# A change to a kernel

A Trainium2 kernel in raw Bass. Each change is traced through the code before it is run; then its result is given, and at the end why.

## The inputs

From the reference program:

~~~python
D_MODEL = 1024
BATCH = 1
SEQ = 256
DEPTH = 2
CHUNK = 64
Q_BLOCK = 128
HEAD_DIM = 64
RMS_EPS = 1e-6
A_HEADS = 4
A_V_DIM = 2 * HEAD_DIM
B_HEADS = 8
IDX_HEADS = 4
IDX_DIM = HEAD_DIM
TOPK_MAX = 256
C_HEADS = D_MODEL // HEAD_DIM
C_LEFT_CHUNKS = 8
C_BAND = (C_LEFT_CHUNKS + 1) * CHUNK
C_REL_CLIP = 128
T5_BUCKETS = 32
T5_MAX_DIST = 1024
T5_HEADS = A_HEADS + B_HEADS
N_GROUPS = 4
EXPERTS_PER_GROUP = 8
N_EXPERTS = N_GROUPS * EXPERTS_PER_GROUP
EXPERT_TOPK = 2
D_EXPERT = D_MODEL // 2
N_EVEN = (DEPTH + 1) // 2
N_ODD = DEPTH // 2
AB_WIDTHS = (A_HEADS * 2 * HEAD_DIM, A_HEADS * 2 * HEAD_DIM, A_HEADS * A_V_DIM,
             B_HEADS * HEAD_DIM, HEAD_DIM, HEAD_DIM, IDX_HEADS * IDX_DIM, IDX_DIM, IDX_HEADS)
AB_SPLITS = tuple(sum(AB_WIDTHS[:i + 1]) for i in range(len(AB_WIDTHS) - 1))
AB_IN = sum(AB_WIDTHS)
AB_OUT = A_HEADS * A_V_DIM + B_HEADS * HEAD_DIM
NEG = -1e30
kernel_name = "hybrid_chunk_causal_diff_dsa_band_hmoe"
def setup_inputs(seed: int = 0) -> dict:
    key = jax.random.key(seed)
    ks = jax.random.split(key, 20)
    f32 = jnp.float32
    def nrm(k, shape, fan_in):
        return jax.random.normal(k, shape, f32) * (fan_in ** -0.5)
    def gain(k, shape):
        return 1.0 + 0.02 * jax.random.normal(k, shape, f32)
    return {
        "x": jax.random.normal(ks[0], (BATCH, SEQ, D_MODEL), f32),
        "t5_bias": 0.2 * jax.random.normal(ks[1], (T5_BUCKETS, T5_HEADS), f32),
        "ln_mix": gain(ks[2], (DEPTH, D_MODEL)),
        "ln_ffn": gain(ks[3], (DEPTH, D_MODEL)),
        "ln_final": gain(ks[4], (D_MODEL,)),
        "ab_w_in": nrm(ks[5], (N_EVEN, D_MODEL, AB_IN), D_MODEL),
        "ab_w_out": nrm(ks[6], (N_EVEN, AB_OUT, D_MODEL), AB_OUT),
        "diff_lambda": 0.1 * jax.random.normal(ks[7], (N_EVEN, 4, HEAD_DIM), f32),
        "diff_subln": gain(ks[8], (N_EVEN, A_V_DIM)),
        "c_w_in": nrm(ks[9], (N_ODD, D_MODEL, 3 * C_HEADS * HEAD_DIM), D_MODEL),
        "c_w_out": nrm(ks[10], (N_ODD, C_HEADS * HEAD_DIM, D_MODEL), C_HEADS * HEAD_DIM),
        "c_rel_bias": 0.2 * jax.random.normal(ks[11], (N_ODD, 2 * C_REL_CLIP + 1, C_HEADS), f32),
        "moe_w_rg": nrm(ks[12], (DEPTH, D_MODEL, N_GROUPS), D_MODEL),
        "moe_b_rg": 0.01 * jax.random.normal(ks[13], (DEPTH, N_GROUPS), f32),
        "moe_w_re": nrm(ks[14], (DEPTH, D_MODEL, N_EXPERTS), D_MODEL),
        "moe_b_re": 0.01 * jax.random.normal(ks[15], (DEPTH, N_EXPERTS), f32),
        "moe_w_gate": nrm(ks[16], (DEPTH, N_EXPERTS, D_MODEL, D_EXPERT), D_MODEL),
        "moe_w_up": nrm(ks[17], (DEPTH, N_EXPERTS, D_MODEL, D_EXPERT), D_MODEL),
        "moe_w_down": nrm(ks[18], (DEPTH, N_EXPERTS, D_EXPERT, D_MODEL), D_EXPERT),
    }
def setup_inputs(seed=0):
    import zlib
    import numpy as np
    out = dict(_drawn_inputs(seed))
    spreads = {}
    factors = {'ln_final': 2.867, 'moe_b_rg': 7.136, 'moe_b_re': 2.922}
    for name, (base, spread) in spreads.items():
        noise = np.random.default_rng([zlib.crc32(name.encode()), seed]).standard_normal(out[name].shape)
        drawn = base * np.exp(spread * noise) if base else spread * noise
        out[name] = __import__('jax').numpy.asarray(drawn.astype(out[name].dtype))
    for name, factor in factors.items():
        out[name] = (out[name] * factor).astype(out[name].dtype)
    return out
~~~

## The kernel

This version passes the check below. Parts that the changes do not touch are left out, as marked.

~~~python
from contextlib import ExitStack
import numpy as np
import concourse.bass as bass
from concourse import mybir
FP32 = mybir.dt.float32
INT32 = mybir.dt.int32
ALU = mybir.AluOpType
ACT = mybir.ActivationFunctionType
AX = mybir.AxisListType
P = 128
SEQ, D, DEPTH = 256, 1024, 2
NT = SEQ // P
NK = D // P
CHUNK = 64
EPS = 1e-6
A_HEADS, B_HEADS, C_HEADS, IDX_HEADS, HD = 4, 8, 16, 4, 64
A_V = 2 * HD
TOPK = SEQ // 4
SCALE = HD ** -0.5
BUCKETS = 32
NEG = -1e30
GONE = -3e38
LAM_INIT = 0.8 - 0.6 * 1.0
GROUPS, PER_GROUP, TOP_EXPERTS = 4, 8, 2
EXPERTS = GROUPS * PER_GROUP
F = D // 2
NF = F // P
ROUTES = GROUPS + EXPERTS
CW = 256
AB_IN = 2500
A_CHUNKS = -(-AB_IN // CW)
C_CHUNKS = 3 * D // CW
IN_CHUNKS = (A_CHUNKS, C_CHUNKS)
IN_WIDTH = (AB_IN, 3 * D)
SLOT_W = NK * CW
OUT_CHUNKS = D * NK // SLOT_W
KPC = NK // OUT_CHUNKS
AT_ONCE = 2
SLOTS = P // AT_ONCE
PAIRS = EXPERTS // AT_ONCE
MAX_PASSES = SEQ // SLOTS
PEELED = 2
LAST = 3
PICKED = SEQ * TOP_EXPERTS
UP_CHUNKS = 4
KPU = NK // UP_CHUNKS
CHUNKS = 2 * UP_CHUNKS + NF
BL = SEQ + P - 1
BW = BL + 1
PICKS = NT * AT_ONCE
UNITS = 16
ATT = 3
FLUSH = 4
PLACES = CHUNKS + OUT_CHUNKS
IN_BIAS = C_HEADS * SEQ // SLOT_W
SPARE = 2
ONCE = 1 + IN_BIAS + 1 + SPARE
ROUND = PLACES // (PLACES - CHUNKS)
def once(i, c):
    return c - OUT_CHUNKS if i == 1 and 0 <= c - OUT_CHUNKS < ONCE else None
def place_of(i, c):
    return (i * CHUNKS + c - (ONCE if (i, c) >= (1, OUT_CHUNKS) else 0)) % PLACES
def signal_of(i, c):
    p = place_of(i, c)
    return p if i < 2 else p - p % 2
def loads(layer, i, c):
    p = signal_of(i, c)
    mixer = p < IN_CHUNKS[layer] or p >= CHUNKS
    return mixer + sum(once(*n) is None and signal_of(*n) == p and (n[0] < 2 or place_of(*n) == p) for n in
                       [divmod(m, CHUNKS) for m in range(i * CHUNKS + c + 1)])
def left_at(p):
    return ROUND * CHUNKS - 1 - max(m for m in range(ROUND * CHUNKS) if once(*divmod(m, CHUNKS)) is None
                                    and place_of(*divmod(m, CHUNKS)) == p)
def used_before(i, c):
    p = place_of(i, c)
    return 1 + max(m for m in range(i * CHUNKS + c) if once(*divmod(m, CHUNKS)) is None and place_of(*divmod(m, CHUNKS)) == p)
def unit_of(layer, u):
    g, qt, j = u // 4, u // 2 % 2, u % 2
    kind = "c" if layer else ("b", "b", "a", "a")[g]
    return kind, 2 * (g if layer else g % 2) + j, qt, P * (qt + 1)
ORDER = ([8, 9, 6, 7, 0, 2, 4, 1, 3, 5], [8, 0, 4, 1, 5, 9, 2, 6, 10, 3, 7, 11])
BY_DVE = ([8, 9, 1, 3], [4, 1, 9, 6, 3, 11])
STEP_AFTER = ([(0, 3), (2, 1), (2, 3), (4, 0), (4, 1), (4, 3), (1, 0), (1, 1), (1, 3), (3, 0), (3, 1), (3, 3),
               (5, 0), (5, 1), (5, 3)],
              [(1, 1), (1, 3), (5, 1), (5, 3), (2, 1), (2, 3), (6, 1), (6, 3), (3, 0), (3, 2), (7, 0), (7, 3),
               (11, 0), (11, 1), (11, 3)])
SPREAD_AFTER = (6, 0)
INDEX_AFTER = {(6, 1): 0, (6, 2): 1, (6, 3): 2, (7, 0): 3}
def events(layer):
    out, step = [], 0
    for pos, c in enumerate(ORDER[layer]):
        for quarter in range(4):
            out.append(("tile", pos, quarter))
            if quarter == 3:
                out.append(("copy", pos, None))
            if layer == 0:
                if (c, quarter) == SPREAD_AFTER:
                    out.append(("spread", None, None))
                if (c, quarter) in INDEX_AFTER:
                    out.append(("index", INDEX_AFTER[c, quarter], None))
            if (c, quarter) in STEP_AFTER[layer]:
                out.append(("step", step, None))
                step += 1
    return out + [("step", n, None) for n in range(step, UNITS + FLUSH)]
OUT_ORDER = ([4, 5, 6, 7, 0, 1, 2, 3], [0, 1, 2, 3, 4, 5, 6, 7])
EARLY = 4
OUT_BANK = (6, 7, 4, 5)
GATHER_BANK = ((0, 1, 2, 3), (6, 7, 4, 5))
PER_BANK = 2
AREA = SLOTS * (AT_ONCE + 1)
COPIES = AT_ONCE * NT
FIRST_COPIES = NK // PER_BANK * COPIES
Y_BANK = (0, 1, 4, 5)
def output_due(n):
    return n >= FLUSH and (n - FLUSH) % 2 == 1
def by_dve(layer, pos):
    return ORDER[layer][pos] in BY_DVE[layer]
def copies(layer, pos):
    return sum(by_dve(layer, n) == by_dve(layer, pos) for n in range(pos + 1))
def build(nc, x, x_turned, gain0, t5, ln_mix, ln_ffn, ln_final, ab_in, ab_out, lam, subln, c_in, c_out, rel,
          w_rg, b_rg, w_re, b_re, w_gate, w_up, w_down, consts, hot_t5, hot_rel, out):
    ctx = ExitStack()
    with ctx:
        def sb(name, shape, dt=FP32):
            return ctx.enter_context(nc.sbuf_tensor(name, shape, dt))
        def sem(name):
            return ctx.enter_context(nc.semaphore(name))
        def per_layer(name):
            return [sem(f"{name}{l}") for l in range(DEPTH)]
        places = sb("places", [P, PLACES, SLOT_W])
        spare_places = sb("spare_places", [P, SPARE, SLOT_W])
        h = sb("h", [P, NT, D])
# ... lines 133 to 135 left out
        gain_att = sb("gain_att", [P, D + ATT * 2 * SEQ])
# ... lines 137 to 142 left out
        PS = ctx.enter_context(nc.psum_tensor("PS", [P, 8, 512], FP32))
        bounce = nc.dram_tensor("bounce", [DEPTH, C_HEADS, BW], FP32, kind="Internal")
        wo = places[:, CHUNKS:PLACES, :].rearrange("p c (k n) -> p c k n", n=D)
        xn = acts[:, 0:NT * D].rearrange("p (t n) -> p t n", t=NT)
        xT = acts[:, NT * D:2 * NT * D].rearrange("p (k n) -> p k n", k=NK)
# ... lines 148 to 153 left out
        before = kon[:, 2 * P:3 * P]
        ones = kon[:, 3 * P:4 * P]
        def at(base, *shape):
            n = int(np.prod(shape))
            ap = mix[:, base:base + n]
            if len(shape) == 2:
                ap = ap.rearrange("p (a b) -> p a b", b=shape[1])
            if len(shape) == 3:
                ap = ap.rearrange("p (a b c) -> p a b c", b=shape[1], c=shape[2])
            return ap
# ... lines 164 to 220 left out
        def place(p):
            return places[:, p, :]
        def whole(i, c):
            n = once(i, c)
            if n is None:
                return place(place_of(i, c))
            if n <= IN_BIAS:
                return raw[:, (n - 1) * SLOT_W:n * SLOT_W]
            if n == IN_BIAS + 1:
                return gain_att[:, 0:SLOT_W]
            return spare_places[:, n - IN_BIAS - 2, :]
        def slot(i, c, e):
            w = SLOT_W // AT_ONCE
            return at((5120, 1536)[e], w) if once(i, c) == 0 else whole(i, c)[:, e * w:(e + 1) * w]
        s_x, s_kon, s_half = [sem(f"x_in{t}") for t in range(NT)], sem("consts_in"), sem("half_set")
        s_tab, s_lamin = sem("tables_in"), sem("lambda_in")
# ... lines 237 to 241 left out
        s_gain, s_ss, s_ms, s_rs, s_xn = sem("gain_in"), sem("squares"), sem("mean_sq"), sem("rstd"), sem("normed")
        s_turn, s_td, s_ta = sem("turned"), sem("turned_dve"), sem("turned_act")
        s_place = [[sem(f"loaded{l}_{p}") for p in range(PLACES)] for l in range(DEPTH)]
        s_once = [sem(f"once_{n}") for n in range(ONCE)]
        s_proj, s_pa, s_pd = per_layer("projected"), per_layer("proj_act"), per_layer("proj_dve")
        s_is, s_ir, s_drop = sem("index_scores"), sem("index_relu"), sem("selection")
# ... lines 248 to 256 left out
        s_go = per_layer("routed")
        s_used = per_layer("chunks_used")
        s_now, s_pk, s_pw = per_layer("columns_copied"), sem("picked"), per_layer("pick_weighted")
        s_wt, s_base = sem("weights_known"), sem("bases_known")
# ... lines 261 to 268 left out
        def raw_rows(l, heads):
            return bass.AP(bounce, l * C_HEADS * BW, [[1, P], [BW, heads], [1, SEQ]])
        block = ctx.enter_context(nc.Block())
        def proj_dst(l, c):
            if l == 0:
                return [qkA[:, 0:2], qkA[:, 2:4], qkA[:, 4:6], qkA[:, 6:8], vA[:, :, 0:CW], vA[:, :, CW:2 * CW],
                        qB[:, 0:2], qB[:, 2:4], kqi[:, 0:2], kqi[:, 2:4]][c]
            return qkC[:, 2 * c:2 * c + 2] if c < 8 else vC[:, :, (c - 8) * CW:(c - 7) * CW]
        @block.sync
        def _(sp):
            def first_loads():
                rows = place(0).rearrange("p (k n) -> p k n", n=CW)
                for half in range(2):
                    ks = slice(half * NK // 2, (half + 1) * NK // 2)
                    sp.dma_start(x_raw[:, ks], x_turned[:, ks]).then_inc(s_xt[half], 16)
                    sp.dma_start(rows[:, ks], in_v[0][ORDER[0][0], :, ks]).then_inc(s_half0 if half else s_place[0][0], 16)
                for t in range(NT):
                    sp.dma_start(h[:, t, :], x[0, t * P:(t + 1) * P, :]).then_inc(s_x[t], 16)
                w_in(0, 1)
                sp.dma_start(kon[:, :], consts).then_inc(s_kon, 16)
                w_in(0, 2)
                w_in(0, 3)
            def w_in(l, pos):
                c = ORDER[l][pos]
                n = min(CW, IN_WIDTH[l] - c * CW)
                dst = place(pos).rearrange("p (k n) -> p k n", n=CW)[:, :, 0:n]
                sp.dma_start(dst, in_v[l][c, :, :, 0:n]).then_inc(s_place[l][pos], 16)
            def first_small():
                sp.dma_start(lamb, lam[0:1].broadcast_to((P, 4, HD))).then_inc(s_lamin, 16)
                sp.dma_start(sublnb, subln[0:1].broadcast_to((P, A_V))).then_inc(s_lamin, 16)
            def router_in(l):
                if l == 0:
                    for k in range(DEPTH):
                        sp.dma_start(br[:, k, 0:GROUPS], b_rg[k:k + 1].broadcast_to((P, GROUPS))).then_inc(s_br, 16)
                        sp.dma_start(br[:, k, GROUPS:ROUTES], b_re[k:k + 1].broadcast_to((P, EXPERTS))).then_inc(s_br, 16)
                sp.dma_start(wr[:, :, 0:GROUPS], w_rg[l].rearrange("(k p) g -> p k g", k=NK)).then_inc(s_wr[l], 16)
                sp.dma_start(wr[:, :, GROUPS:ROUTES], w_re[l].rearrange("(k p) g -> p k g", k=NK)).then_inc(s_wr[l], 16)
            def w_out(l, c):
                sp.dma_start(wo[:, c], out_v[l][c]).then_inc(s_place[l][CHUNKS + c], 16)
            def block_of(c):
                if c < 2 * UP_CHUNKS:
                    return (w_gate, c) if c < UP_CHUNKS else (w_up, c - UP_CHUNKS)
                return w_down, c - 2 * UP_CHUNKS
            def chunk(l, pair, i, c):
                n = once(i, c)
                signal = s_place[l][place_of(i, c)] if n is None else s_once[n]
                src, j = block_of(c)
                if n == 0:
                    w = SLOT_W // AT_ONCE
                    for e in range(AT_ONCE):
                        sp.dma_start(slot(i, c, e), src[l, pair, j // 2, :, j % 2, e * w:(e + 1) * w]).then_inc(signal, 16)
                    return
                sp.dma_start(whole(i, c), src[l, bass.ds(pair, 1), j // 2, :, j % 2].rearrange("o p n -> p (o n)")).then_inc(signal, 16)
            def two_chunks(l, pair, i, c):
                src, j = block_of(c)
                p = place_of(i, c)
                dst = places[:, p:p + 2, :].rearrange("p c n -> p (c n)")
                sp.dma_start(dst, src[l, bass.ds(pair, 1), j // 2].rearrange("o p c n -> p (o c n)")).then_inc(s_place[l][p], 16)
            for l in range(DEPTH):
                if l == 0:
                    first_loads()
                    first_small()
                    sp.wait_ge(s_vecsb, 2)
                    sp.dma_start(bounce.ap()[0, 0:A_HEADS + B_HEADS], rows_t5).then_inc(s_vecout, 16)
                    sp.dma_start(bounce.ap()[1], rows_rel).then_inc(s_vecout, 16)
                    sp.wait_ge(s_vecout, 32)
                    sp.dma_start(bias[:, 0:A_HEADS + B_HEADS, :], raw_rows(0, A_HEADS + B_HEADS)).then_inc(s_z[0], 16)
                for c in range(0 if l else 4, IN_CHUNKS[l]):
                    if l:
                        sp.wait_ge(s_used[0], trips * CHUNKS - left_at(c))
                    w_in(l, c)
                if l:
                    sp.dma_start(bias[:, :, :], raw_rows(1, C_HEADS)).then_inc(s_z[1], 16)
                router_in(l)
                for c in range(OUT_CHUNKS):
                    if l:
                        sp.wait_ge(s_used[0], trips * CHUNKS - left_at(CHUNKS + c))
                    w_out(l, c)
                for c in range(CHUNKS):
                    if c < IN_CHUNKS[l]:
                        sp.wait_ge(s_proj[l], c + 1)
                    chunk(l, 0, 0, c)
                for c in range(OUT_CHUNKS + ONCE - SPARE, OUT_CHUNKS + ONCE):
                    chunk(l, 1, 1, c)
                sp.wait_ge(s_lo, UNITS * l + UNITS)
                if l == 0:
                    sp.wait_ge(s_ssa, 3 * 4)
                for c in range(OUT_CHUNKS + 1, OUT_CHUNKS + 1 + IN_BIAS):
                    chunk(l, 1, 1, c)
                for m in range(OUT_CHUNKS):
                    sp.wait_ge(s_od[l], 3 + m + 1)
                    chunk(l, 1, 1, m)
                sp.wait_ge(s_xn, 5 * l + 3)
                chunk(l, 1, 1, OUT_CHUNKS + 1 + IN_BIAS)
                sp.wait_ge(s_ss, 2 * (2 * l + 1) + 2)
                chunk(l, 1, 1, OUT_CHUNKS)
                for c in range(OUT_CHUNKS + ONCE, CHUNKS):
                    sp.wait_ge(s_used[l], used_before(1, c))
                    chunk(l, 1, 1, c)
                for i in range(2, ROUND):
                    for c in range(0, CHUNKS, 2):
                        sp.wait_ge(s_used[l], used_before(i, c + 1))
                        two_chunks(l, i, i, c)
                sp.wait_ge(s_go[l], 1)
                trips = sp.snap(sp.value_load(more_passes[0:1, 0:1], min_val=0, max_val=MAX_PASSES - 1) * PAIRS + PAIRS)
                with sp.Fori(0, trips // ROUND - 1) as g:
                    for i in range(ROUND, 2 * ROUND):
                        for c in range(0, CHUNKS, 2):
                            sp.wait_ge(s_used[l], g * (ROUND * CHUNKS) + used_before(i, c + 1))
                            two_chunks(l, (g * ROUND + i) % PAIRS, i, c)
            for q in range(2 * NT):
                t, cols = q // 2, slice(q % 2 * D // 2, (q % 2 + 1) * D // 2)
                sp.wait_ge(s_xn, DEPTH * 5 - 2 + q + 1)
                sp.dma_start(out[0, t * P:(t + 1) * P, cols], xn[:, t, cols]).then_inc(s_final, 16)
            sp.wait_ge(s_final, 16 * 2 * NT)
        @block.gpsimd
        def _(pool):
            pool.memset(half, -0.5).then_inc(s_half, 1)
            def rstd_of(n, t):
                pool.wait_ge(s_ss, 2 * n + t + 1)
                pool.tensor_scalar(rstd[:, t:t + 1], ss[:, t:t + 1], 1.0 / D, EPS, ALU.mult, ALU.add).then_inc(s_ms, 1)
                pool.wait_ge(s_ms, 2 * n + t + 1)
                pool.tensor_tensor(rstd[:, t:t + 1], rstd[:, t:t + 1], half[:, 0:1], ALU.pow).then_inc(s_rs, 1)
            def carry_waits(site):
                pool.tensor_tensor(spare[:, site:site + 1], half[:, 0:1], half[:, 0:1], ALU.mult)
            pool.wait_ge(s_half, 1)
            for t in range(NT):
                rstd_of(0, t)
            for l in range(DEPTH):
                if l == 0:
                    for n in range(4):
                        cols = slice(2 * n, 2 * n + 2)
                        pool.wait_ge(s_ssa, 3 * n + 3)
                        pool.tensor_scalar(rsa[:, cols], ssa[:, cols], 1.0 / A_V, EPS, ALU.mult, ALU.add).then_inc(s_msa, 1)
                        pool.wait_ge(s_msa, n + 1)
                        pool.tensor_tensor(rsa[:, cols], rsa[:, cols], half[:, 0:2], ALU.pow).then_inc(s_rsa, 1)
                        pool.wait_ge(s_rsa, 2 * n + 1)
                        ya = xn[:, n % 2, CW * (n // 2):CW * (n // 2 + 1)].rearrange("p (a n) -> p a n", n=A_V)
                        pool.tensor_tensor(ya, ya, rsa[:, cols].unsqueeze(2).broadcast_to((P, 2, A_V)), ALU.mult).then_inc(s_rsa, 1)
                        pool.wait_ge(s_rsa, 2 * n + 2)
# ... lines 409 to 411 left out
                def pick_rows(i, first=False):
                    experts = bass.ds(i % PAIRS * AT_ONCE, AT_ONCE)
                    if not first:
                        pool.wait_ge(s_pw[l], i * PICKS)
                    pool.tensor_copy(now, rank[:, :, experts]).then_inc(s_now[l], 1)
                    pool.tensor_copy(now_w, comb[:, :, experts]).then_inc(s_now[l], 1)
                    pool.tensor_copy(now_slots, kon[:, bass.ds(i // PAIRS * SLOTS + 4 * P, SLOTS)]).then_inc(s_now[l], 1)
                    pool.wait_ge(s_now[l], i * 3 + 3)
# ... lines 420 to 436 left out
                more = pool.value_load(more_passes[0:1, 0:1], min_val=0, max_val=MAX_PASSES - 1)
                with pool.Fori(0, pool.snap(more * PAIRS + (PAIRS - PEELED - 1))) as i:
                    pick_rows(i + (PEELED + 1))
                if l + 1 < DEPTH:
                    for t in range(NT):
# ... lines 442 to 445 left out
        def _(act):
            gains = [ln_mix[0:1], ln_ffn[0:1], ln_mix[1:2], ln_ffn[1:2], ln_final.rearrange("(a d) -> a d", a=1)]
            def load_gain(n):
                if n > 1:
                    act.wait_ge(s_xn, 5 * (n // 2) + 2 * (n % 2) - 2)
                act.dma_start(gain, gains[n].broadcast_to((P, D))).then_inc(s_gain, 16)
            def squares(n, t, junk):
                act.activation(junk, h[:, t], ACT.Square, accum_out=ss[:, t:t + 1]).then_inc(s_ss, 1)
            def turn_copy(j, t):
                act.wait_ge(s_turn, 4 * j + 2 * t + 2)
                act.activation(xT[:, 4:8, t * P:(t + 1) * P], PS[:, 2 * t + 1].rearrange("p (k n) -> p k n", k=4), ACT.Copy)\
                    .then_inc(s_ta, 1)
            def exps(l, u):
                act.wait_ge(s_lo, UNITS * l + u + 1)
                n = unit_of(l, u)[3]
                for j in range(2):
                    act.activation(att[:, u % ATT, j, 0:n], att[:, u % ATT, j, 0:n], ACT.Exp, bias=nmax[:, u % ATT, j:j + 1],
                                   accum_out=den[:, 2 * u + j:2 * u + j + 1]).then_inc(s_ex, 1)
            def probs_copy(l, u):
                kind, _, _, n = unit_of(l, u)
                w = n if kind == "a" else 2 * n
                act.wait_ge(s_tp, UNITS * l + u + 1)
                if u >= 2:
                    act.wait_ge(s_pv, UNITS * l + u - 1)
                act.activation(pT[:, u % 2, 0:w], PS[:, 2 + u % 2, 0:w], ACT.Copy).then_inc(s_pt, 1)
            def outputs(l, u):
                kind, i, qt, _ = unit_of(l, u)
                act.wait_ge(s_pv, UNITS * l + u + 1)
                act.activation((qB if kind == "b" else qkC)[:, i, qt * P:(qt + 1) * P], PS[:, 4 + u % 2, 0:P], ACT.Copy)\
                    .then_inc(s_out[l], 1)
            def outputs_a(u):
                g, qt = u // 4, u // 2 % 2
                n = 2 * (g - 2) + qt
                act.wait_ge(s_pv, u + 1)
                for j in range(2):
                    act.activation(sqa[:, n, j * A_V:(j + 1) * A_V], PS[:, 4 + qt, j * A_V:(j + 1) * A_V], ACT.Square,
                                   accum_out=ssa[:, 2 * n + j:2 * n + j + 1]).then_inc(s_ssa, 1)
                act.activation(xn[:, qt, CW * (g - 2):CW * (g - 1)], PS[:, 4 + qt, 0:CW], ACT.Copy).then_inc(s_ssa, 1)
            def spread_copy():
                act.wait_ge(s_spread, 1)
                act.activation(vB, PS[:, 5, 0:NT * HD].rearrange("p (t n) -> p t n", t=NT), ACT.Copy).then_inc(s_vb, 1)
                act.activation(wI, PS[:, 5, NT * HD:NT * (HD + IDX_HEADS)].rearrange("p (t n) -> p t n", t=NT), ACT.Copy,
                               scale=(IDX_HEADS ** -0.5) * (HD ** -0.5)).then_inc(s_vb, 1)
            def index_relu(v):
                n = P * (v // 2 + 1)
                act.wait_ge(s_is, v + 1)
                if v == 0:
                    act.wait_ge(s_vecout, 32)
                if v >= 2:
                    act.wait_ge(s_drop, 2 * (v - 1))
                act.activation(att[:, v % 2, :, 0:n], PS[:, 0:2, 0:n], ACT.Relu).then_inc(s_ir, 1)
            def mixer(l):
                for what, n, _ in events(l):
                    if what == "copy" and not by_dve(l, n):
                        act.wait_ge(s_proj[l], n + 1)
                        act.activation(proj_dst(l, ORDER[l][n]), PS[:, 6 + n % 2].rearrange("p (a n) -> p a n", a=2), ACT.Copy)\
# ... lines 502 to 506 left out
                    elif what == "step":
                        if n == 0 and l:
                            act.wait_ge(s_xn, 5 * l)
                        if 2 <= n <= UNITS + 1:
                            probs_copy(l, n - 2)
                        if n < UNITS:
                            exps(l, n)
                        if output_due(n) and unit_of(l, n - FLUSH)[0] == "a":
                            outputs_a(n - FLUSH)
                        if n >= FLUSH and unit_of(l, n - FLUSH)[0] != "a":
                            outputs(l, n - FLUSH)
            act.dma_start(gain_col, gain0).then_inc(s_gcol, 16)
# ... lines 519 to 535 left out
            for l in range(DEPTH):
# ... lines 537 to 547 left out
                def counts_copy(t):
                    act.wait_ge(s_rk, 2 * NT * l + 2 * t + 2)
                    act.activation(known[:, t], PS[:, 5, t * P:t * P + 2 * EXPERTS + 1], ACT.Copy).then_inc(s_known, 1)
                def exps_of(t):
                    for j, (a, b) in enumerate(((rd_g, re_g), (rd_e, re_e))):
                        act.wait_ge(s_rd, 2 * NT * l + 2 * t + j + 1)
                        act.activation(b[:, t], a[:, t], ACT.Exp).then_inc(s_re, 1)
# ... lines 555 to 564 left out
                def gathered_copy(b):
                    act.wait_ge(s_g, NK * l + b + 1)
                    act.activation(sorted_x[0][:, b * 512:(b + 1) * 512], PS[:, GATHER_BANK[0][b]], ACT.Copy).then_inc(s_xa, 1)
                def entry_of(i, e, j):
                    return act.value_load(tables[0:1, j, bass.ds(i * AT_ONCE + e, 1)], min_val=0, max_val=(SEQ, SLOTS, SEQ)[j])
                def entries_of(i, e):
                    return [entry_of(i, e, j) for j in range(3)]
                def ranges(entries, ready, blocks=slice(0, NK), first_of_all=False):
                    for e in range(AT_ONCE):
                        first, to, second = entries[e]
                        for t, start, at_col in ((0, first, e * SLOTS), (1, second, to + e * SLOTS)):
                            src = acts[:, bass.ds(start + (NT * D if t == 0 else 0), NK * SEQ)].rearrange("p (b n) -> p b n", b=NK)
                            dst = mix[:, bass.ds(at_col, NK * AREA)].rearrange("p (b n) -> p b n", b=NK)
                            if not (first_of_all and e == t == 0):
                                act.wait_ge(s_xg[l], ready + 2 * e + t)
                            act.activation(dst[:, blocks, 0:SLOTS], src[:, blocks, 0:SLOTS], ACT.Copy).then_inc(s_xg[l], 1)
                def experts(i, first=False, final=False):
                    if not final:
                        entries = [entries_of(i + 1, e) for e in range(AT_ONCE)]
                    act.wait_ge(s_used[l], i * CHUNKS + UP_CHUNKS)
                    if not first:
                        act.wait_ge(s_ht[l], i)
                    act.activation(hid, PS[:, 2], ACT.Silu).then_inc(s_si[l], 1)
                    if not final:
                        act.wait_ge(s_used[l], i * CHUNKS + 2 * UP_CHUNKS)
                        ranges(entries, i * COPIES + FIRST_COPIES)
                    act.wait_ge(s_ht[l], i + 1)
                    act.activation(hidT, PS[:, 2].rearrange("p (k n) -> p k n", k=NF), ACT.Copy).then_inc(s_hT[l], 1)
                    act.wait_ge(s_used[l], i * CHUNKS + CHUNKS)
                    act.activation(ye[:, 0:512], PS[:, 6], ACT.Copy).then_inc(s_ya[l], 1)
                for b in range(NK // PER_BANK):
                    gathered_copy(b)
                counts_copy(1)
                act.wait_ge(s_base, 3 * l + 2)
                early = [[0 if (j, e) == (0, 0) else entry_of(0, e, j) for j in range(2)] for e in range(AT_ONCE)]
                act.wait_ge(s_base, 3 * l + 3)
                entries = [early[0] + [0], early[1] + [entry_of(0, 1, 2)]]
                exps_of(1)
                for b in range(NK // PER_BANK):
                    act.wait_ge(s_xd, NK // PER_BANK * l + b + 1)
                    if b == 0:
                        act.wait_ge(s_xa, NK // PER_BANK * (l + 1))
                    ranges(entries, b * COPIES, slice(b * PER_BANK, (b + 1) * PER_BANK), b == 0)
                act.wait_ge(s_go[l], 1)
                experts(0, first=True)
                experts(1)
                act.wait_ge(s_used[l], CHUNKS + OUT_CHUNKS + ONCE)
                load_gain(2 * l + 2)
                act.wait_ge(s_go[l], 1)
                more = act.value_load(more_passes[0:1, 0:1], min_val=0, max_val=MAX_PASSES - 1)
                trips = act.snap(more * PAIRS + PAIRS)
                with act.Fori(0, trips - (PEELED + LAST)) as i:
                    experts(i + PEELED)
                for n in range(LAST, 0, -1):
                    experts(trips - n, final=(n == 1))
                for t in range(NT):
                    act.wait_ge(s_add[l], 2 * (t + 1))
                    squares(2 * l + 2, t, xn[:, t])
        @block.vector
        def _(dve):
            chain = [0]
            def link(ins):
                chain[0] += 1
                ins.then_inc(s_dve, 1)
                dve.wait_ge(s_dve, chain[0])
            def scaled(n, t, cols=slice(0, D)):
                dve.wait_ge(s_rs, 2 * n + t + 1)
                dve.wait_ge(s_gain, 16 * n)
                dve.scalar_tensor_tensor(xn[:, t, cols], h[:, t, cols], rstd[:, t:t + 1], gain[:, cols], ALU.mult, ALU.mult)\
                    .then_inc(s_xn, 1)
            def norm(n):
                for t in range(NT):
                    scaled(n, t)
            def turn_copy(j, t):
                dve.wait_ge(s_turn, 4 * j + 2 * t + 1)
                dve.tensor_copy(xT[:, 0:4, t * P:(t + 1) * P], PS[:, 2 * t].rearrange("p (k n) -> p k n", k=4)).then_inc(s_td, 1)
            def mask_bias(l, heads):
                dve.wait_ge(s_z[l], 16)
                link(dve.memset(bias[0:CHUNK, 0:heads, 0:CHUNK], NEG))
            def first_of(k, scores, top, out_sel, w):
                link(dve.tensor_scalar(over[:, 0:w], scores, top, 0.0, ALU.is_gt, ALU.add, accum_out=left[:, 0:1]))
                link(dve.tensor_scalar(same[:, 0:w], scores, top, None, ALU.is_equal))
                link(dve.tensor_scalar(left[:, 1:2], left[:, 0:1], -1.0, float(k), ALU.mult, ALU.add))
                link(dve.tensor_tensor_scan(cand[:, 0:w], same[:, 0:w], same[:, 0:w], 0.0, ALU.add, ALU.max))
                link(dve.scalar_tensor_tensor(same[:, 0:w], cand[:, 0:w], left[:, 1:2], same[:, 0:w], ALU.is_le, ALU.mult))
                link(dve.tensor_tensor(out_sel, same[:, 0:w], over[:, 0:w], ALU.add))
            def select(qt):
# ... lines 652 to 667 left out
                for r in range(TOPK // 8):
                    link(dve.max(top8, cand[:, 0:n]))
                    if r + 1 < TOPK // 8:
                        link(dve.match_replace(cand[:, 0:n], top8, cand[:, 0:n], GONE))
                first_of(TOPK, isc[:, 0:n], top8[:, 7:8], same[:, 0:n], n)
                link(dve.tensor_scalar(drop[qt][:, 0:n], same[:, 0:n], -1.0, -NEG, ALU.add, ALU.mult))
            def logits(l, u):
# ... lines 675 to 686 left out
                if kind == "b":
                    link(dve.tensor_tensor(a, a, drop[qt][:, 0:n].unsqueeze(1).broadcast_to((P, 2, n)), ALU.add))
                dve.tensor_reduce(nmax[:, u % ATT, :], a, AX.X, ALU.max, negate=True).then_inc(s_lo, 1)
            def combine(l, u):
                kind, _, _, n = unit_of(l, u)
# ... lines 692 to 702 left out
            def mixer(l):
                for what, n, _ in events(l):
                    if what == "copy" and by_dve(l, n):
                        dve.wait_ge(s_proj[l], n + 1)
                        src = PS[:, 6 + n % 2].rearrange("p (a n) -> p a n", a=2)
                        if l == 0 and n == 0:
                            dve.wait_ge(s_rbs, 1)
                            dve.tensor_tensor(kqi[:, 0:2], src, rstd_rows.unsqueeze(1).broadcast_to((P, 2, SEQ)), ALU.mult)\
                                .then_inc(s_pd[0], 1)
                            scale_x()
                        elif l == 0 and n == 1:
                            m = AB_IN % P
                            dve.tensor_tensor(kqi[:, 2], src[:, 0], rstd_rows, ALU.mult)
# ... lines 716 to 719 left out
                    elif what == "spread":
                        dve.wait_ge(s_spread, 2)
                        dve.tensor_copy(kqi[HD:P, 0:4:3], PS[HD:P, 4].rearrange("p (a n) -> p a n", a=2)).then_inc(s_twice, 1)
                    elif what == "index" and n % 2 == 1:
                        select(n // 2)
                    elif what == "step":
# ... lines 726 to 731 left out
            def residual(l, q):
                t, n = q // 2, q % 2
                dve.wait_ge(s_od[l], q + 1 if q < 3 else 3 + OUT_CHUNKS)
                dve.tensor_tensor(h[:, t, 512 * n:512 * n + 512], PS[:, OUT_BANK[q]], h[:, t, 512 * n:512 * n + 512], ALU.add)\
                    .then_inc(s_h, 1)
            def gained(l, t, b):
                dve.wait_ge(s_h, 4 * l + 2 * t + b + 1)
                if t == 0 and b == 0:
                    dve.wait_ge(s_gain, 16 * (2 * l + 1))
                cols = slice(512 * b, 512 * b + 512)
                ins = dve.tensor_tensor(xn[:, t, cols], h[:, t, cols], gain[:, cols], ALU.mult)
                if b or t:
                    ins.then_inc(s_xn, 1)
            def rescaled(l, t):
                dve.wait_ge(s_turn, 4 * (2 * l + 1) + 2 * t + 2)
                dve.wait_ge(s_rs, 2 * (2 * l + 1) + t + 1)
                dve.tensor_scalar(xn[:, t], xn[:, t], rstd[:, t:t + 1], None, ALU.mult)
# ... lines 749 to 756 left out
            def ge(a):
                return a.rearrange("p (g e) -> p g e", g=GROUPS)
            def by_expert(t):
                return group[:, t].unsqueeze(2).broadcast_to((P, GROUPS, PER_GROUP))
            def route(l, t):
                def col(a):
                    return a[:, t:t + 1]
# ... lines 764 to 766 left out
                link(dve.scalar_tensor_tensor(lg[:, t], PS[:, 6 + t, P:P + ROUTES], rstd[:, t:t + 1], br[:, l], ALU.mult, ALU.add))
                link(dve.tensor_reduce(col(gm), lg[:, t, 0:GROUPS], AX.X, ALU.max))
                dve.tensor_scalar(rd_g[:, t], lg[:, t, 0:GROUPS], col(gm), None, ALU.subtract).then_inc(s_rd, 1)
                link(dve.tensor_scalar(group[:, t], lg[:, t, 0:GROUPS], col(gm), None, ALU.is_equal))
# ... lines 771 to 784 left out
                dve.tensor_tensor_scan(chose_before[:, t, EXPERTS + 1:2 * EXPERTS + 1], chose[:, t], chose[:, t], 0.0,
                                       ALU.add, ALU.max).then_inc(s_ch, 1)
            def weights(l, t, known=None):
                def col(a):
                    return a[:, t:t + 1]
# ... lines 790 to 803 left out
            def picks(l, t):
                dve.wait_ge(s_rk, 2 * NT * l + 2 * t + 1)
                link(dve.scalar_tensor_tensor(prod[:, t], PS[:, 4, t * P:t * P + EXPERTS], 1.0, chose[:, t], ALU.add, ALU.mult,
                                              accum_out=both[:, t:t + 1]))
                link(dve.tensor_reduce(late[:, t:t + 1], prod[:, t], AX.X, ALU.max))
                link(dve.tensor_tensor(early[:, t:t + 1], both[:, t:t + 1], late[:, t:t + 1], ALU.subtract))
                iota = kon[:, 4 * P:4 * P + SEQ]
                link(dve.tensor_scalar(pick[:, t], iota, late[:, t:t + 1], None, ALU.is_equal))
                dve.scalar_tensor_tensor(pick[:, t], iota, early[:, t:t + 1], pick[:, t], ALU.is_equal, ALU.add).then_inc(s_pk, 1)
            def later_entries():
                for j in range(1, MAX_PASSES):
                    cols = slice(j * EXPERTS, (j + 1) * EXPERTS)
                    part = prod[0:1, 1]
                    dve.tensor_scalar(tables[0:1, 0, cols], known[0:1, 0, EXPERTS:2 * EXPERTS], float(SLOTS * j), float(SEQ),
                                      ALU.add, ALU.min)
                    link(dve.tensor_scalar(part, known[0:1, 0, 0:EXPERTS], -float(SLOTS * j), 0.0, ALU.add, ALU.max))
                    link(dve.tensor_scalar(tables[0:1, 1, cols], part, float(SLOTS), None, ALU.min))
                    link(dve.tensor_scalar(part, known[0:1, 0, 0:EXPERTS], -1.0, float(SLOTS * j), ALU.mult, ALU.add))
                    link(dve.scalar_tensor_tensor(part, part, 0.0, known[0:1, 1, EXPERTS:2 * EXPERTS], ALU.max, ALU.add))
                    link(dve.tensor_scalar(tables[0:1, 2, cols], part, float(SEQ), None, ALU.min))
# ... lines 824 to 841 left out
            def gathered_copy(l, b):
                dve.wait_ge(s_g, NK * l + NK // PER_BANK + b + 1)
                dve.tensor_copy(sorted_x[1][:, b * 512:(b + 1) * 512], PS[:, GATHER_BANK[1][b]]).then_inc(s_xd, 1)
# ... lines 845 to 852 left out
            def scale_x():
                dve.wait_ge(s_xua, NK // 2)
                for half in range(2):
                    ks = slice(half * NK // 2, (half + 1) * NK // 2)
                    dve.tensor_tensor(xT[:, ks], x_gained[:, ks], rstd_rows.unsqueeze(1).broadcast_to((P, NK // 2, SEQ)), ALU.mult)\
                        .then_inc(s_xs, 1)
                dve.wait_ge(s_vec, 1)
                dve.tensor_copy(rows_t5, PS[0:A_HEADS + B_HEADS, 4, 0:BW]).then_inc(s_vecsb, 1)
            def lambdas():
                dve.wait_ge(s_lamin, 32)
                for j in range(2):
                    link(dve.tensor_tensor(lamb[:, 2 * j], lamb[:, 2 * j], lamb[:, 2 * j + 1], ALU.mult))
                    dve.tensor_reduce(lsum[:, j:j + 1], lamb[:, 2 * j], AX.X, ALU.add).then_inc(s_lred, 1)
                dve.wait_ge(s_lexp, 1)
                link(dve.tensor_tensor(nlam, lsum[:, 3:4], lsum[:, 2:3], ALU.subtract))
                link(dve.tensor_scalar(nlam, nlam, -LAM_INIT, None, ALU.add))
                link(dve.tensor_scalar(sublnb, sublnb, 1.0 - LAM_INIT, None, ALU.mult))
            for l in range(DEPTH):
# ... lines 871 to 899 left out
                ranks(l)
                def experts(i):
                    dve.wait_ge(s_used[l], i * CHUNKS + 2 * UP_CHUNKS)
                    dve.wait_ge(s_si[l], i + 1)
                    dve.tensor_tensor(hid, PS[:, 3], hid, ALU.mult).then_inc(s_hi[l], 1)
                    dve.wait_ge(s_pkt[l], i + 1)
                    dve.tensor_copy(pickT, PS[:, 3, 0:NT * P].rearrange("p (t n) -> p t n", t=NT)).then_inc(s_pkT[l], 1)
                    dve.wait_ge(s_used[l], i * CHUNKS + CHUNKS)
                    dve.tensor_copy(ye[:, 512:1024], PS[:, 7]).then_inc(s_yd[l], 1)
                experts(0)
# ... lines 910 to 926 left out
        def _(pe):
            mm = nc.tensor.matmul
            turns = [0]
            def half_turn(t, b):
                for kk in range(4):
                    last = nc.tensor.transpose(PS[:, 2 * t + b, kk * P:(kk + 1) * P], xn[:, t, (4 * b + kk) * P:(4 * b + kk + 1) * P], ident)
                last.then_inc(s_turn, 1)
            def turn(t):
                for b in range(2):
                    half_turn(t, b)
                turns[0] += 1
            def turned(t=1):
                pe.wait_ge(s_td, turns[0] + t - 1)
                pe.wait_ge(s_ta, turns[0] + t - 1)
            def copied(l, c):
                pos = ORDER[l].index(c)
                pe.wait_ge((s_pd if by_dve(l, pos) else s_pa)[l], copies(l, pos))
# ... lines 944 to 971 left out
            def pair_scores(q, kt, qt, n, signal):
                for j in range(2):
                    last = mm(PS[:, j, 0:n], q[HD * j:HD * j + HD, qt * P:(qt + 1) * P],
                              kt[HD * j:HD * j + HD, 0:n], start=True, stop=True)
                last.then_inc(signal, 1)
            def rstd_along():
                pe.wait_ge(s_kon, 16)
                for t in range(NT):
                    pe.wait_ge(s_dg, t + 1)
                    last = mm(PS[:, 0, t * P:(t + 1) * P], ones, rstd_diag[:, t], start=True, stop=True)
                last.then_inc(s_rb, 1)
            def bias_rows():
                pe.wait_ge(s_tab, 16 * 4)
                mm(PS[0:A_HEADS + B_HEADS, 4, 0:BW], tab5, hot5, start=True, stop=True).then_inc(s_vec, 1)
                for a in range(2):
                    last = mm(PS[0:C_HEADS, 5, 0:BW], tabr[:, a], hotr[:, a], start=(a == 0), stop=(a == 1))
                last.then_inc(s_vec, 1)
            def spread():
                copied(0, 8)
                copied(0, 9)
                pe.wait_ge(s_vecsb, 2)
                for t in range(NT):
                    for n, o, src in ((HD, t * HD, kqi[HD:P, 0]), (IDX_HEADS, NT * HD + t * IDX_HEADS, kqi[HD:HD + IDX_HEADS, 3])):
                        last = nc.tensor.transpose(PS[:, 5, o:o + n], src[:, t * P:(t + 1) * P], ident[HD:HD + n, HD:HD + n])
                last.then_inc(s_spread, 1)
                for j in range(2):
                    last = mm(PS[HD:P, 4, j * SEQ:(j + 1) * SEQ], ident[0:HD, 0:HD], kqi[0:HD, 3 * j], start=True, stop=True)
                last.then_inc(s_spread, 1)
            def index_scores(v):
                if v:
                    pe.wait_ge(s_ir, v)
                else:
                    pe.wait_ge(s_twice, 1)
                pair_scores(kqi[:, 1 + v % 2], kqi[:, 3], v // 2, P * (v // 2 + 1), s_is)
# ... lines 1006 to 1023 left out
            def turn_probs(l, u):
                kind, _, qt, n = unit_of(l, u)
                pe.wait_ge(s_co, UNITS * l + u + 1)
                if u >= 2:
                    pe.wait_ge(s_pt, UNITS * l + u - 1)
                for j in range(1 if kind == "a" else 2):
                    for kt in range(n // P):
                        o = (j * (n // P) + kt) * P
                        last = nc.tensor.transpose(PS[:, 2 + u % 2, o:o + P], att[:, u % ATT, j, kt * P:(kt + 1) * P], ident)
                last.then_inc(s_tp, 1)
# ... lines 1034 to 1061 left out
            def out_part(l, q, part, signal=False):
                t, b = q // 2, q % 2
                for m in part:
                    k = m if q == 3 else OUT_ORDER[l][m]
                    if q == 0:
                        pe.wait_ge(s_place[l][CHUNKS + k // KPC], 16)
                    if l:
                        src = qkC[:, k]
# ... lines 1070 to 1077 left out
            def early_out(l, n):
                q, part = n // 2, range(n % 2 * EARLY // 2, (n % 2 + 1) * EARLY // 2)
                if n == 0:
                    pe.wait_ge(s_out[l], 8)
                if part[0] == 0:
                    copied(l, ORDER[l][q - 2])
                out_part(l, q, part)
            def turn_heads(t):
                for b in range(2):
                    for kk in range(2):
                        k = 2 * b + kk
                        last = nc.tensor.transpose(PS[:, 2 * t + b, kk * P:(kk + 1) * P], xn[:, t, k * P:(k + 1) * P], ident)
                    last.then_inc(s_turn, 1)
                turns[0] += 1
# ... lines 1092 to 1114 left out
            def route(l, t, ks=range(NK)):
                if t == 0:
                    pe.wait_ge(s_wr[l], 32)
                for k in ks:
                    if k == 0:
                        pe.wait_ge(s_td, turns[0])
                    if k == NK // 2:
                        pe.wait_ge(s_ta, turns[0])
                    last = mm(PS[0:ROUTES, 6 + t, 0:P], wr[:, k, :], xT[:, k, t * P:(t + 1) * P], start=(k == 0), stop=(k == NK - 1))
                if NK - 1 in ks:
                    last.then_inc(s_lT, 1)
            def route_back(l, t):
                pe.wait_ge(s_lc, NT * l + t + 1)
                nc.tensor.transpose(PS[:, 6 + t, P:P + ROUTES], logT[0:ROUTES, t], ident[0:ROUTES, 0:ROUTES]).then_inc(s_lg, 1)
            def ranks(l, t):
                pe.wait_ge(s_ch, NT * l + t + 1)
                o = t * P
                mm(PS[:, 4, o:o + EXPERTS], before, chose_before[:, t, 0:EXPERTS], start=True, stop=False)
                mm(PS[:, 4, o:o + EXPERTS], ones, chose_before[:, t, EXPERTS:2 * EXPERTS], start=False, stop=True).then_inc(s_rk, 1)
                mm(PS[:, 5, o:o + 2 * EXPERTS + 1], ones, chose_before[:, t], start=True, stop=True).then_inc(s_rk, 1)
            def gather(l, t):
                pe.wait_ge(s_pk, NT * l + t + 1)
                for b, bank in enumerate(GATHER_BANK[t]):
                    if bank == 5:
                        pe.wait_ge(s_known, NT * (l + 1))
                    for kk in range(PER_BANK):
                        k = b * PER_BANK + kk
                        last = mm(PS[:, bank, kk * SEQ:(kk + 1) * SEQ], xn[:, t, k * P:(k + 1) * P], pick[:, t], start=True, stop=True)
                    last.then_inc(s_g, 1)
            def experts(l):
                def chunk_there(n, c, rounds):
                    if once(n, c) is not None:
                        pe.wait_ge(s_once[once(n, c)], (AT_ONCE if once(n, c) == 0 else 1) * 16 * (l + 1))
                    else:
                        pe.wait_ge(s_place[l][signal_of(n, c)], rounds * (16 * (ROUND * CHUNKS // PLACES)) + 16 * loads(l, n, c))
                def up_chunk(i, first, n, rounds, c):
                    part = c // UP_CHUNKS
# ... lines 1152 to 1161 left out
                    for kk in range(KPU):
                        k = c % UP_CHUNKS * KPU + kk
                        for e in range(AT_ONCE):
                            last = mm(PS[e * SLOTS:(e + 1) * SLOTS, 2 + part, :], xg[:, k, e * SLOTS:(e + 1) * SLOTS],
                                      w[e][:, kk, :], start=(k == 0), stop=(k == NK - 1))
                    last.then_inc(s_used[l], 1)
                def down_chunk(n, rounds, k):
                    chunk_there(n, 2 * UP_CHUNKS + k, rounds)
                    w = [slot(n, 2 * UP_CHUNKS + k, e) for e in range(AT_ONCE)]
                    for b in range(2):
                        for e in range(AT_ONCE):
                            last = mm(PS[e * SLOTS:(e + 1) * SLOTS, 6 + b, :], hidT[:, k, e * SLOTS:(e + 1) * SLOTS],
                                      w[e][:, 512 * b:512 * b + 512], start=(k == 0), stop=(k == NF - 1))
                    last.then_inc(s_used[l], 1)
                def scatter(q, first=False, final=False):
                    t, b = q // 2, q % 2
                    last = mm(PS[:, Y_BANK[q]], pickT[:, t], ye[:, 512 * b:512 * b + 512], start=first, stop=final)
                    if final:
                        last.then_inc(s_sca[l], 1)
                def ye_there(i):
                    pe.wait_ge(s_ya[l], i + 1)
                    pe.wait_ge(s_yd[l], i + 1)
                    pe.wait_ge(s_pkT[l], i + 1)
# ... lines 1185 to 1264 left out
_INS = ["x", "x_turned", "gain_column", "t5_bias", "ln_mix", "ln_ffn", "ln_final", "ab_w_in", "ab_w_out", "diff_lambda", "diff_subln", "c_w_in",
# ... lines 1266 to 1286 left out
    def mixer_in(w):
        chunks = -(-w.shape[1] // CW)
        padded = np.zeros((D, chunks * CW), w.dtype)
        padded[:, :w.shape[1]] = w
        return padded.reshape(NK, P, chunks, CW).transpose(2, 1, 0, 3)
    def mixer_out(w):
        return w.reshape(OUT_CHUNKS, KPC, P, D).transpose(0, 2, 1, 3)
    def up(w):
        return w.reshape(DEPTH, PAIRS, AT_ONCE, UP_CHUNKS // 2, 2, KPU, P, F).transpose(0, 1, 3, 6, 4, 2, 5, 7) \
            .reshape(DEPTH, PAIRS, UP_CHUNKS // 2, P, 2, SLOT_W)
    def down(w):
        return w.reshape(DEPTH, PAIRS, AT_ONCE, NF // 2, 2, P, D).transpose(0, 1, 3, 5, 4, 2, 6).reshape(DEPTH, PAIRS, NF // 2, P, 2, SLOT_W)
# ... lines 1299 to 1302 left out
def kernel(**inputs):
# ... lines 1304 to 1309 left out
    for name in _INS + ["consts", "hot_t5", "hot_rel"]:
# ... lines 1311 to 1313 left out
        args.append(nc.dram_tensor(f"in_{name}", a.shape, mybir.dt.from_np(a.dtype), kind="ExternalInput").ap())
    args.append(nc.dram_tensor("out_0", (1, SEQ, D), FP32, kind="ExternalOutput").ap())
# ... lines 1316 to 1319 left out
~~~

## The check

Each version is built for the chip and then run in the instruction-level simulator with its race detector on. The run must end, and the outputs must be finite and agree with the reference within bounds. A version can fail by a data race, a semaphore race, a deadlock, NaN or inf, wrong values, a read of memory that it has not written, or a refusal by the build. The simulator fills memory that was never written with NaN and refuses most reads of bytes that still belong to an earlier tile.

## Change 1, to the kernel above

~~~diff
--- before.py
+++ after.py
@@ -56,10 +56,11 @@
 SPARE = 2
 ONCE = 1 + IN_BIAS + 1 + SPARE
 ROUND = PLACES // (PLACES - CHUNKS)
+KEPT = ROUND - 1
 def once(i, c):
-    return c - OUT_CHUNKS if i == 1 and 0 <= c - OUT_CHUNKS < ONCE else None
+    return c - OUT_CHUNKS if i == KEPT and 0 <= c - OUT_CHUNKS < ONCE else None
 def place_of(i, c):
-    return (i * CHUNKS + c - (ONCE if (i, c) >= (1, OUT_CHUNKS) else 0)) % PLACES
+    return (i * CHUNKS + c - (ONCE if (i, c) >= (KEPT, OUT_CHUNKS) else 0)) % PLACES
 def signal_of(i, c):
     p = place_of(i, c)
     return p if i < 2 else p - p % 2
@@ -69,8 +70,7 @@
     return mixer + sum(once(*n) is None and signal_of(*n) == p and (n[0] < 2 or place_of(*n) == p) for n in
                        [divmod(m, CHUNKS) for m in range(i * CHUNKS + c + 1)])
 def left_at(p):
-    return ROUND * CHUNKS - 1 - max(m for m in range(ROUND * CHUNKS) if once(*divmod(m, CHUNKS)) is None
-                                    and place_of(*divmod(m, CHUNKS)) == p)
+    return 2 * ROUND * CHUNKS - 1 - max(m for m in range(2 * ROUND * CHUNKS) if place_of(*divmod(m, CHUNKS)) == p)
 def used_before(i, c):
     p = place_of(i, c)
     return 1 + max(m for m in range(i * CHUNKS + c) if once(*divmod(m, CHUNKS)) is None and place_of(*divmod(m, CHUNKS)) == p)
@@ -349,30 +349,31 @@
                         sp.wait_ge(s_proj[l], c + 1)
                     chunk(l, 0, 0, c)
                 for c in range(OUT_CHUNKS + ONCE - SPARE, OUT_CHUNKS + ONCE):
-                    chunk(l, 1, 1, c)
+                    chunk(l, KEPT, KEPT, c)
                 sp.wait_ge(s_lo, UNITS * l + UNITS)
                 if l == 0:
                     sp.wait_ge(s_ssa, 3 * 4)
                 for c in range(OUT_CHUNKS + 1, OUT_CHUNKS + 1 + IN_BIAS):
-                    chunk(l, 1, 1, c)
+                    chunk(l, KEPT, KEPT, c)
                 for m in range(OUT_CHUNKS):
                     sp.wait_ge(s_od[l], 3 + m + 1)
                     chunk(l, 1, 1, m)
                 sp.wait_ge(s_xn, 5 * l + 3)
-                chunk(l, 1, 1, OUT_CHUNKS + 1 + IN_BIAS)
+                chunk(l, KEPT, KEPT, OUT_CHUNKS + 1 + IN_BIAS)
                 sp.wait_ge(s_ss, 2 * (2 * l + 1) + 2)
-                chunk(l, 1, 1, OUT_CHUNKS)
-                for c in range(OUT_CHUNKS + ONCE, CHUNKS):
+                chunk(l, KEPT, KEPT, OUT_CHUNKS)
+                for c in range(OUT_CHUNKS, CHUNKS):
                     sp.wait_ge(s_used[l], used_before(1, c))
                     chunk(l, 1, 1, c)
-                for i in range(2, ROUND):
+                for i in range(2, 2 * ROUND):
                     for c in range(0, CHUNKS, 2):
-                        sp.wait_ge(s_used[l], used_before(i, c + 1))
-                        two_chunks(l, i, i, c)
+                        if once(i, c) is None:
+                            sp.wait_ge(s_used[l], used_before(i, c + 1))
+                            two_chunks(l, i, i, c)
                 sp.wait_ge(s_go[l], 1)
                 trips = sp.snap(sp.value_load(more_passes[0:1, 0:1], min_val=0, max_val=MAX_PASSES - 1) * PAIRS + PAIRS)
-                with sp.Fori(0, trips // ROUND - 1) as g:
-                    for i in range(ROUND, 2 * ROUND):
+                with sp.Fori(0, trips // ROUND - 2) as g:
+                    for i in range(2 * ROUND, 3 * ROUND):
                         for c in range(0, CHUNKS, 2):
                             sp.wait_ge(s_used[l], g * (ROUND * CHUNKS) + used_before(i, c + 1))
                             two_chunks(l, (g * ROUND + i) % PAIRS, i, c)
@@ -607,14 +608,15 @@
                     ranges(entries, b * COPIES, slice(b * PER_BANK, (b + 1) * PER_BANK), b == 0)
                 act.wait_ge(s_go[l], 1)
                 experts(0, first=True)
-                experts(1)
-                act.wait_ge(s_used[l], CHUNKS + OUT_CHUNKS + ONCE)
+                for n in range(1, ROUND):
+                    experts(n)
+                act.wait_ge(s_used[l], KEPT * CHUNKS + OUT_CHUNKS + ONCE)
                 load_gain(2 * l + 2)
                 act.wait_ge(s_go[l], 1)
                 more = act.value_load(more_passes[0:1, 0:1], min_val=0, max_val=MAX_PASSES - 1)
                 trips = act.snap(more * PAIRS + PAIRS)
-                with act.Fori(0, trips - (PEELED + LAST)) as i:
-                    experts(i + PEELED)
+                with act.Fori(0, trips - (ROUND + LAST)) as i:
+                    experts(i + ROUND)
                 for n in range(LAST, 0, -1):
                     experts(trips - n, final=(n == 1))
                 for t in range(NT):
~~~

### Trace

1. Hunks in order.
 - Constants: `KEPT = ROUND - 1`; `once` and `place_of` move the single-use chunks from trip 1 to trip KEPT. This touches the `places` indices, `s_place`, `s_once`, and the lifetimes of `raw`, `gain_att`, `spare_places` and the `mix` slots.
 - `left_at`: the span becomes two rounds, without the `once` filter. It feeds the layer 1 waits on `s_used[0]`.
 - SP: the early loads become `chunk(l, KEPT, KEPT, c)`. Trip 1 loads c = 4..11 into places. The peeled trips become 2..7 with a `once` test. The Fori runs `trips // ROUND - 2` times over i = 8..11.
 - ACT: trips 1..3 are peeled, the gain load waits for a later `s_used`, and the Fori starts at ROUND.

2. Constants. CHUNKS = 12, OUT_CHUNKS = 4, PLACES = 16, IN_BIAS = 2, SPARE = 2, ONCE = 6, ROUND = 4, KEPT = 3, PAIRS = 16. The single-use chunks are now (3,4)..(3,9), with numbers 0..5.

3. Places by hand.
 - Trip 0: 0..11. Trip 1: 12..15, 0..7. Trip 2: 8..15, 0..3.
 - Trip 3: c 0..3 at 4..7; c 4..9 elsewhere; c 10, 11 at (46-6) % 16 = 8 and 9.
 - Trip 4: 42 + c gives 10..15, 0..5. Trip 5: 6..15, 0, 1. Trip 6: 2..13. Trip 7: 14, 15, 0..9. Trip 8: 90 + c gives 10.. again.

 From (3,10) on the sequence is linear, and 48 % 16 = 0, so trip i + 4 repeats trip i for i >= 4.

4. Does `two_chunks` always get an even first place with its neighbour inside the tensor? Pair starts are 8, 10, 12, 14, 0, 2 (trip 2); 4, 6, 8 (trip 3); 10.. (trip 4); 6.. (trip 5); 2.. (trip 6); 14, 0.. (trip 7). All are even and the highest slice is 14:16. In trip 3 the pairs c = 4, 6, 8 have both halves single-use, so `if once(i, c) is None` skips exactly those three. Closed.

5. Does each reuse wait for the last reader?
 - `used_before(1, c)` for c = 4..11 (places 0..7) finds (0,0)..(0,7), so the waits are 1..8.
 - (2,0): `used_before(2, 1)`, place 9, (0,9), wait 10. (2,4): place 13, (1,1), wait 14. (2,8): place 1, (1,5), wait 18.
 - (3,0): place 5, (1,9), wait 22. (3,10): place 9, (2,1), wait 26.
 - (4,0): place 11, (2,3), wait 28. (5,2): place 9, (3,11), wait 48. (7,10): place 9, (5,3), wait 64.

 The even place's occupant always comes one chunk before the odd one's. `last.then_inc(s_used[l], 1)` sits on a matmul, and the TensorE page of the Trainium skill states that matmuls complete in program order. So the count covers both places. The single-use chunks also increment `s_used`, and `m` counts them too, so the numbers agree.

6. Is the Fori steady at g >= 1? `used_before(8, 1)` is place 11, last held by (6,9): m = 81, wait 82. Every predecessor of trips 8..11 is 16 chunks back, at m >= 80, beyond the break at (3,4)..(3,9). Adding 48 per g is therefore exact. Trip 4 is not steady ((4,0) looks back 22 chunks), and the diff peels trips 4..7. Total: 8 + 4(trips/4 - 2) = trips. With `more` = 0 there are 16 trips and two rounds; with 3 there are 64 and 14 rounds.

7. Do the semaphore targets in `loads` match the increments?
 - Place 0, layer 0: the mixer load (its other half goes to `s_half0`), (0,0), (1,4), (2,8) give 4, target 64 for (2,8). (2,9) has signal 0 but place 1, so it adds nothing: also 64.
 - Place 1: mixer, (0,1), (1,5) give 48, each on its own semaphore, since `signal_of` returns p for i < 2 and `chunk` signals `s_place[l][place_of(i, c)]`.
 - Place 10, layer 0: no mixer, (0,10), (2,2) give 32. Place 12: `w_out`, (1,0), (2,4) give 48.

 Trips n = 4..7 against n + 4 differ by 48 linear chunks, three loads per even place, which is the `16 * (ROUND * CHUNKS // PLACES)` term. Could two transfers in flight share one count? A later load on a semaphore follows the `s_used`, or over a mixer load the `s_proj` or `s_od`, of a chunk whose matmul waited for the earlier load. No.

8. `left_at`: range(96), whose last 16 indices 80..95 cover all places linearly. The unfiltered places of (3,4)..(3,9) sit at m = 40..45 and never win the max. T = 12 * trips is a multiple of 48, so the last user of p is T - 1 - left and the wait T - left is its completion. Closed.

9. Does SP deadlock by reaching `s_go` later? It now first passes `used_before(7, 11)` = 64, so PE must get into trip 5. PE needs loads for trips 0..5, and SP issues those in order before (7,10). ACT waits for `s_go` on its own queue, and no printed chain makes that signal depend on SP reading `more_passes`. The old order already waited for trip 2 chunks before `s_go`. The late read of `more_passes` precedes the loads of trip 8 and on, so a layer 1 rewrite after the layer 0 experts follows it.

10. Early single-use loads keep their waits, and only the source pair and the reader change.
 - `chunk(l, KEPT, KEPT, c)` reads pair 3, and `slot(3, c, e)` resolves by the same `once`.
 - `chunk_there` expects 16(l + 1), or 32(l + 1) for number 0, one load set per layer. Layer 1 loads come after waits near T on `s_used[0]`, at least 192 minus at most 15, well past 46.

11. Are the longer-lived buffers overwritten before trip 3 reads them?
 - `gain_att[:, 0:SLOT_W]` (number 3, chunk (3,7)): the gain load waits for 36 + 4 + 6 = 46, the count after (3,9). ACT's `experts(3)` has already waited for 48.
 - The `att` part and `raw` are written again in the next mixer; `raw` by an SP load behind the layer 1 waits.
 - `spare_places` is reloaded after those same waits.
 - The `mix` slots of number 0 are 1536..2559 and 5120..6143. `ranges` writes at most 7*192 + 64 + 64 + 63 = 1535, one below the slot.
 - The addresses of the other `mix` buffers are left out. The expert buffers seen (`hid`, `hidT`, `ye`, `pickT`) are already written in trip 0, while the slot was occupied in the earlier layout too; no printed buffer starts only in trips 1 to 3.

12. ACT counts: 1 + 3 + (trips - 7) + 3 = trips. The Fori has at least 9 trips and starts at i + 4. `entries_of(4, e)` at the end of `experts(3)` indexes 8 and 9, inside the first pass of 32 experts. `load_gain(2l + 2)` waits for `s_xn` 3 or 8, long reached, and the DVE consumer waits for `s_gain`. Nothing before the next norm needs the new gain, so the later load holds up no one.

13. PE's outer trip loop is left out (partly `up_chunk` too). A loop body cannot contain the single-use trip, and with static places it has to unroll by ROUND; a peel of a whole round fits both layouts, but the unseen lines are not relied on beyond that.

14. Weighing: no hazard was found in places, counts, trip totals or lifetimes. The riskiest new access is the gain load over chunk (3,7), closed by `act.wait_ge(s_used[l], KEPT * CHUNKS + OUT_CHUNKS + ONCE)`; after it comes the reuse of place 9 across the break, closed by the wait of 48 at (5,2). The remaining doubt lies in PE's unseen loop and the unseen `mix` addresses. The forecast is that the version passes.

Verdict before the run: it passes the check (chance of passing: 87 in 100).

### Result

The version passed the check. It also gave the right result on a Trainium2 chip.

## Why change 1 passed

A near version failed with a data race:

~~~text
RaceCondition: Single-core race (core 0)
READ(gain_att) without proper synchronization with prior op WRITE(gain_att) that updates gain_in to 32, but this READ only waited on gain_in >= 16. The prior op is SDMA packets on HWDGE queue of Activation (qActDynamicHW) engines 0,1,2,3,4,5,6,7,8,9,10,11,12,13,14,15 (#6 on engine 0).
Prior Instruction I-1536 : ACT DMACopy wait:S[normed]>=3 out=[dt.float32@gain_att_set:[[2560, 128], [1, 1024]]] in=[dt.float32@in_ln_mix_set+1024:[[0, 128], [1, 1024]]] queue=qActDynamicHW mode=Copy oob_is_err=True cce_op=AluOpType.bypass single_packet=False ant_dge_precooked=True  update:S[gain_in]+=16
[cut]
~~~

From that version to this one:

~~~diff
--- before.py
+++ after.py
@@ -366,5 +366,5 @@
                     sp.wait_ge(s_used[l], used_before(1, c))
                     chunk(l, 1, 1, c)
-                for i in range(2, ROUND):
+                for i in range(2, 2 * ROUND):
                     for c in range(0, CHUNKS, 2):
                         if once(i, c) is None:
@@ -373,6 +373,6 @@
                 sp.wait_ge(s_go[l], 1)
                 trips = sp.snap(sp.value_load(more_passes[0:1, 0:1], min_val=0, max_val=MAX_PASSES - 1) * PAIRS + PAIRS)
-                with sp.Fori(0, trips // ROUND - 1) as g:
-                    for i in range(ROUND, 2 * ROUND):
+                with sp.Fori(0, trips // ROUND - 2) as g:
+                    for i in range(2 * ROUND, 3 * ROUND):
                         for c in range(0, CHUNKS, 2):
                             sp.wait_ge(s_used[l], g * (ROUND * CHUNKS) + used_before(i, c + 1))
@@ -609,12 +609,13 @@
                 act.wait_ge(s_go[l], 1)
                 experts(0, first=True)
-                experts(1)
-                act.wait_ge(s_used[l], CHUNKS + OUT_CHUNKS + ONCE)
+                for n in range(1, ROUND):
+                    experts(n)
+                act.wait_ge(s_used[l], KEPT * CHUNKS + OUT_CHUNKS + ONCE)
                 load_gain(2 * l + 2)
                 act.wait_ge(s_go[l], 1)
                 more = act.value_load(more_passes[0:1, 0:1], min_val=0, max_val=MAX_PASSES - 1)
                 trips = act.snap(more * PAIRS + PAIRS)
-                with act.Fori(0, trips - (PEELED + LAST)) as i:
-                    experts(i + PEELED)
+                with act.Fori(0, trips - (ROUND + LAST)) as i:
+                    experts(i + ROUND)
                 for n in range(LAST, 0, -1):
                     experts(trips - n, final=(n == 1))
~~~

It could most easily have broken at the reuse of `gain_att`. With `KEPT` = 3, single-use chunk 3 is (3,7), loaded into `gain_att[:, 0:SLOT_W]` and read by PE as index 43 in `s_used` order. ACT later overwrites columns 0 to 1023 there through `load_gain(2 * l + 2)`.

The lines that keep it right are the peel `for n in range(1, ROUND):`, which puts the load after `experts(3)`, and the wait `act.wait_ge(s_used[l], KEPT * CHUNKS + OUT_CHUNKS + ONCE)`: 36 + 4 + 6 = 46, which is past 44, the count once (3,7) is done. `experts(n)` for n up to 3 has already waited for 48.

The near version kept `experts(1)` (last wait 24) and the wait `CHUNKS + OUT_CHUNKS + ONCE` = 22. I-1536 fits `load_gain(2)`: source `in_ln_mix_set+1024`, wait `S[normed]>=3`, 1024 columns, `gain_in` to 32. With `gain_in` proved only to 16, a read of `gain_att` was not ordered with that load. The message cuts off the reader; it is likely a PE matmul on chunk (3,7).

The rule is in the code: a buffer lent to a weight chunk may be refilled only after the count that covers its last reader. The PSUM page supports using that count: an increment attached to the matmul fires on completion.

The trace in hindsight. The forecast was right. Step 11 decided it, with the 46 and 48 that guard `gain_att`.

Step 5 is false at "(7,10): place 9, (5,3), wait 64": chunk (6,7), index 79, has linear place 73 % 16 = 9 and comes later, so the wait is 80. Step 9 repeats it: "`used_before(7, 11)` = 64, so PE must get into trip 5" should be 80 and trip 6, so loads for trips 0..6 are needed, not "0..5". SP issues those in order before (7,10), so the conclusion holds.

Step 12 is false where it puts `entries_of(4, e)` "at the end of `experts(3)`": the code calls it first in `experts`, before any wait there. The indices 8 and 9 stand.

Step 14 is false where it calls the wait of 48 at (5,2) a reuse of place 9 "across the break": the earlier user (3,11), index 47, already lies after the break, 16 chunks back. The reuse of place 9 across the break is at (3,10), with its wait of 26.

Step 11's `mix` addresses and step 13's PE loop rested on left-out lines. The result shows neither broke this run, and no deadlock arose from SP's later wait on `s_go`.

To carry over. When a buffer lent to prefetched weights is consumed in a later trip, recompute the completion count that every refill of that buffer waits for, and check that it covers the new last reader, here 46 against the old 22.
